# A change to a kernel

A Trainium2 kernel in Tile. Each change is traced through the code before it is run; then its result is given, and at the end why.

## The reference

~~~python
import math
import jax, jax.numpy as jnp
from jax import lax
import numpy as np
D_MODEL = 1024
BATCH = 1
SEQ = 2048
DEPTH = 1
GLA_HEADS = 4
GLA_DK = 64
GLA_DV = 128
GLA_QK_WIDTH = GLA_HEADS * GLA_DK
GLA_WIDTH = GLA_HEADS * GLA_DV
GATE_RANK = 16
GATE_NORMALIZER = 16.0
CHUNK = 64
CONV_WIDTH = D_MODEL // 2
CONV_GROUPS = 8
CONV_K = 3
MIX_WIDTH = GLA_WIDTH + CONV_WIDTH
D_FF = int(math.ceil(8 * D_MODEL / 3 / 256) * 256)
NORM_EPS = 1e-6
COL_Q = GLA_QK_WIDTH
COL_K = GLA_QK_WIDTH
COL_V = GLA_WIDTH
COL_G = GLA_WIDTH
COL_A = GATE_RANK
COL_CB = CONV_WIDTH
COL_CC = CONV_WIDTH
COL_CH = CONV_WIDTH
IN_COLS = COL_Q + COL_K + COL_V + COL_G + COL_A + COL_CB + COL_CC + COL_CH
kernel_name = "hymba_gla_shortconv_block"
def rmsnorm(x, g):
    xf = x.astype(jnp.float32)
    y = xf * lax.rsqrt(jnp.mean(xf * xf, axis=-1, keepdims=True) + NORM_EPS)
    return (y * g.astype(jnp.float32)).astype(x.dtype)
def gla_chunked(q, k, v, log_a):
    bsz, seq, heads, dk = q.shape
    dv = v.shape[-1]
    n_chunks = seq // CHUNK
    def to_chunks(t):
        return t.astype(jnp.float32).reshape(bsz, n_chunks, CHUNK, heads, t.shape[-1]).transpose(1, 0, 3, 2, 4)
    q, k, v, log_a = to_chunks(q), to_chunks(k), to_chunks(v), to_chunks(log_a)
    b = jnp.cumsum(log_a, axis=-2)
    b_last = b[..., -1:, :]
    q_i = q * jnp.exp(b)
    k_i = k * jnp.exp(-b)
    k_s = k * jnp.exp(b_last - b)
    causal = jnp.tril(jnp.ones((CHUNK, CHUNK), dtype=bool))
    scores = jnp.einsum('nbhck,nbhsk->nbhcs', q_i, k_i)
    scores = jnp.where(causal, scores, 0.0)
    o_intra = jnp.einsum('nbhcs,nbhsv->nbhcv', scores, v)
    chunk_kv = jnp.einsum('nbhsk,nbhsv->nbhkv', k_s, v)
    chunk_decay = jnp.exp(b_last[..., 0, :])
    def step(state, inp):
        dec, kv_c = inp
        return dec[..., None] * state + kv_c, state
    state0 = jnp.zeros((bsz, heads, dk, dv), jnp.float32)
    _, state_prev = lax.scan(step, state0, (chunk_decay, chunk_kv))
    o_inter = jnp.einsum('nbhck,nbhkv->nbhcv', q_i, state_prev)
    o = o_intra + o_inter
    return o.transpose(1, 0, 3, 2, 4).reshape(bsz, seq, heads, dv)
def causal_depthwise_conv(u, w):
    seq = u.shape[1]
    u_pad = jnp.pad(u, ((0, 0), (CONV_K - 1, 0), (0, 0)))
    y = w[0] * u_pad[:, 0:seq]
    for j in range(1, CONV_K):
        y = y + w[j] * u_pad[:, j:j + seq]
    return y
def setup_inputs(seed: int = 0) -> dict:
    key = jax.random.key(seed)
    ks = jax.random.split(key, 16)
    f32 = jnp.float32
    n = lambda k, shape, scale: (jax.random.normal(k, shape, f32) * scale)
    return {
        "x": n(ks[0], (BATCH, SEQ, D_MODEL), 1.0),
        "norm1_g": 1.0 + n(ks[1], (DEPTH, D_MODEL), 0.02),
        "w_in": n(ks[2], (DEPTH, D_MODEL, IN_COLS), D_MODEL ** -0.5),
        "w_gate_up": n(ks[3], (DEPTH, GATE_RANK, GLA_QK_WIDTH), GATE_RANK ** -0.5),
        "b_gate": n(ks[4], (DEPTH, GLA_QK_WIDTH), 0.01),
        "gla_norm_g": 1.0 + n(ks[5], (DEPTH, GLA_DV), 0.02),
        "conv_w": n(ks[6], (DEPTH, CONV_K, CONV_WIDTH), CONV_K ** -0.5),
        "w_out": n(ks[7], (DEPTH, MIX_WIDTH, D_MODEL), MIX_WIDTH ** -0.5),
        "norm2_g": 1.0 + n(ks[8], (DEPTH, D_MODEL), 0.02),
        "w_ffn_gate": n(ks[9], (DEPTH, D_MODEL, D_FF), D_MODEL ** -0.5),
        "w_ffn_up": n(ks[10], (DEPTH, D_MODEL, D_FF), D_MODEL ** -0.5),
        "w_ffn_down": n(ks[11], (DEPTH, D_FF, D_MODEL), D_FF ** -0.5),
        "norm_f_g": 1.0 + n(ks[12], (D_MODEL,), 0.02),
    }
def reference(x, norm1_g, w_in, w_gate_up, b_gate, gla_norm_g, conv_w, w_out,
              norm2_g, w_ffn_gate, w_ffn_up, w_ffn_down, norm_f_g):
    bsz, seq, _ = x.shape
    splits = np.cumsum([COL_Q, COL_K, COL_V, COL_G, COL_A, COL_CB, COL_CC])
    for l in range(DEPTH):
        h = rmsnorm(x, norm1_g[l])
        proj = h @ w_in[l]
        p_q, p_k, p_v, p_g, p_a, c_b, c_c, c_h = jnp.split(proj, splits, axis=-1)
        q = p_q.reshape(bsz, seq, GLA_HEADS, GLA_DK) * (GLA_DK ** -0.5)
        k = p_k.reshape(bsz, seq, GLA_HEADS, GLA_DK)
        v = p_v.reshape(bsz, seq, GLA_HEADS, GLA_DV)
        gate_logits = (p_a @ w_gate_up[l] + b_gate[l]).astype(jnp.float32)
        log_a = (jax.nn.log_sigmoid(gate_logits) / GATE_NORMALIZER).reshape(bsz, seq, GLA_HEADS, GLA_DK)
        o = gla_chunked(q, k, v, log_a)
        o = rmsnorm(o, gla_norm_g[l]).astype(x.dtype)
        o = o * jax.nn.silu(p_g.reshape(bsz, seq, GLA_HEADS, GLA_DV))
        o_gla = o.reshape(bsz, seq, GLA_WIDTH)
        u = c_c * c_h
        o_conv = c_b * causal_depthwise_conv(u, conv_w[l])
        mixed = jnp.concatenate([o_gla, o_conv], axis=-1) @ w_out[l]
        x = x + mixed
        h2 = rmsnorm(x, norm2_g[l])
        ffn = (jax.nn.silu(h2 @ w_ffn_gate[l]) * (h2 @ w_ffn_up[l])) @ w_ffn_down[l]
        x = x + ffn
    return rmsnorm(x, norm_f_g)
_drawn_inputs = setup_inputs
def setup_inputs(seed=0):
    import zlib
    import numpy as np
    out = dict(_drawn_inputs(seed))
    spreads = {}
    factors = {'b_gate': 8.0, 'gla_norm_g': 6.834, 'norm2_g': 4.98, 'norm_f_g': 2.887}
    for name, (base, spread) in spreads.items():
        noise = np.random.default_rng([zlib.crc32(name.encode()), seed]).standard_normal(out[name].shape)
        drawn = base * np.exp(spread * noise) if base else spread * noise
        out[name] = __import__('jax').numpy.asarray(drawn.astype(out[name].dtype))
    for name, factor in factors.items():
        out[name] = (out[name] * factor).astype(out[name].dtype)
    return out
~~~

## The kernel

This version passes the check below. Parts that the changes do not touch are left out, as marked.

~~~python
from contextlib import ExitStack, contextmanager
from collections import deque
from functools import partial
from itertools import chain
import concourse.bass as bass
import concourse.tile as tile
from concourse import mybir
from concourse._compat import with_exitstack
from concourse.masks import make_identity
F32 = mybir.dt.float32
F32R = mybir.dt.float32r
U32 = mybir.dt.uint32
# ... lines 13 to 16 left out
DRAM = bass.MemoryType.DRAM
P = 128
D = 1024
SEQ = 2048
PB = 512
NB = SEQ // PB
KD = D // P
PT = PB // P
HEADS = 4
# ... lines 26 to 32 left out
PRODUCTS = [
    ("A11", "B11"), ("S1", "T1"), ("S2", "T2"), ("A12", "B21"),
    ("S3", "T3"), ("S4", "B22"), ("A22", "T4"),
]
LATER = ("B21", "T3", "B22", "T4")
WHOLE = ("T3", "B22", "T4")
# ... lines 39 to 41 left out
def tile_hymba_block(ctx, tc, x, xt, win, wa, wgu, wout, wffn, wdown, wdown_first, small, out):
    nc = tc.nc
    act, dve, pool, pe = nc.scalar, nc.vector, nc.gpsimd, nc.tensor
    def pool_of(name, bufs, **kw):
        return ctx.enter_context(tc.tile_pool(name=name, bufs=bufs, **kw))
# ... lines 47 to 50 left out
    tp = pool_of("tp", 9)
    tiny = pool_of("tiny", 2)
    ps = pool_of("ps", 8, space=PSUM)
    dram = pool_of("dram", 1, space=DRAM)
    mixing = ExitStack()
    mixer = mixing.enter_context(tc.tile_pool(name="mixer", bufs=1))
    mtiny = mixing.enter_context(tc.tile_pool(name="mtiny", bufs=2))
    bx = [mixing.enter_context(tc.tile_pool(name="bx", bufs=11)), None]
# ... lines 59 to 78 left out
    scores = mixer.tile([P, HEADS, P], F32, name="scores")
# ... lines 80 to 84 left out
    def scratch(name, n):
        return [
            [dram.tile([P, PB], F32, name=f"{name}{b}_{i}") for i in range(n)] for b in range(NB)
        ]
    def made_ahead(name, n):
        return dram.tile([P, PB] if n in WHOLE else [P, 2, PB], F32, name=name)
    s_kq, s_d, s_v, s_g = scratch("sk", 4), scratch("sd", 2), scratch("sv", 4), scratch("sg", 4)
    s_x1 = scratch("sx", KD)
    parts = [[], [], [2], [2]]
    s_mix = scratch("sm", 4)
    s_pair = {
# ... lines 96 to 101 stand in the diff
            for k in range(4)
        ]
        for n in ("T1", "T2", "T3", "T4")
    }
    s_act = [
        [
            {
                n: made_ahead(f"sa{half}_{m}_{n}", n)
                for n in ("B11", "B12", "B21", "B22", "T1", "T2", "T3", "T4")
            }
            for m in range(NF // 2)
        ]
        for half in range(2)
    ]
    s_h2 = {n: [dram.tile([P, PB], F32, name=f"sf{n}_{k}") for k in range(4)] for n in LATER}
# ... lines 117 to 126 left out
    def tt(name):
        return tp.tile([P, PB], F32, name=name, tag="t")
    def bt(name, shape=(P, PB)):
        return bx[0].tile(list(shape), F32, name=name, tag="b")
    def load(dst, src):
        return nc.sync.dma_start(dst, src)
    def store(dst, src):
        return nc.sync.dma_start(dst, src)
    last_hi, last_lo, raw_loads, last_exp = [], [], [], []
    last_out = []
    unit_splits, unsplit, held, last_plus, with_marks = [], [], [], [], []
    all_plus = []
    @contextmanager
    def behind(marks):
        with ExitStack() as stack:
            for m in marks:
                stack.enter_context(tc.issue_after(m.ins))
            yield
    tails, late, ordered = {}, [], []
    def queued(eng, issue):
        with behind([tails[eng]] if eng in tails else []):
            tails[eng] = issue()
        return tails[eng]
    def catch_up():
        while late:
            last_lo[:] = [queued(dve, late.pop(0))]
    def split_in_order(src, hi, lo, gain=None):
        scale = 1.0 if gain is None else gain
        last_hi[:] = [queued(act, lambda: act.activation(hi, src, AF.Copy, scale=scale))]
        catch_up()
        top = hi.bitcast(F32)
        if gain is None:
            late.append(lambda: dve.tensor_tensor(lo, src, top, ALU.subtract))
        else:
            late.append(
                lambda: dve.scalar_tensor_tensor(lo, src, gain, top, ALU.mult, ALU.subtract)
            )
    def split(src, hi, lo):
        if ordered:
            return split_in_order(src, hi, lo)
        last_hi[:] = [act.activation(hi, src, AF.Copy)]
        last_lo[:] = [dve.tensor_tensor(lo, src, hi.bitcast(F32), ALU.subtract)]
        return last_lo[0]
# ... lines 170 to 174 left out
    def newton(y, v, l, y0):
        dve.tensor_tensor(l, y0, y0, ALU.mult)
        dve.scalar_tensor_tensor(l, l, -0.5, v, ALU.mult, ALU.mult)
        dve.scalar_tensor_tensor(y, l, 1.5, y0, ALU.add, ALU.mult)
    def column_rstd(ssq, n, rb=None):
        rb = ssq if rb is None else rb
        tot = bank("tot")
        pe.matmul(tot[:], ones[:], ssq[:], start=True, stop=True)
        finish_rstd(rb, tot, n)
        return rb
    def position_rstd(n, rbs, *sums):
        s, rb = bank("rs"), bank("rb_ps")
        tot, v, l = [s[:, i * PT : (i + 1) * PT] for i in range(3)]
        y = tiny.tile([P, PT], F32, name="py", tag="py")[:]
        for t in range(PT):
            for i, ssq in enumerate(sums):
# ... lines 191 to 194 left out
        dve.tensor_scalar(v, tot, 1.0 / n, EPS, ALU.mult, ALU.add)
        rsqrt_by_exponent(v, l, y)
        rep = bt("rep", (P, PT, P))
        last_rep[:] = [
            dve.tensor_copy(rep[:], y.rearrange("p (t c) -> p t c", c=1).to_broadcast([P, PT, P]))
        ]
        yield
        for t in range(PT):
            pe.transpose(rb[:, t * P : (t + 1) * P], rep[:, t, :], ident[:])
        rbs.append(rb)
    def rsqrt_by_exponent(v, l, y):
        li = l.bitcast(I32)
        dve.tensor_scalar(li, v.bitcast(I32), 1, None, ALU.arith_shift_right)
        dve.tensor_scalar(y.bitcast(I32), li, -1, 0x5F3759DF, ALU.mult, ALU.add)
        for _ in range(3):
            dve.tensor_tensor(l, v, y, ALU.mult)
            dve.scalar_tensor_tensor(l, l, -0.5, y, ALU.mult, ALU.mult)
            dve.scalar_tensor_tensor(y, l, 1.5, y, ALU.add, ALU.mult)
    last_rep = []
    def finish_rstd(v, tot, n, rb=None):
        l, y0 = bt("l"), bt("y0")
        act.activation(l[:], tot[:], AF.Ln, bias=eps[:], scale=1.0 / n)
        last_exp[:] = [act.activation(y0[:], l[:], AF.Exp, scale=-0.5)]
# ... lines 218 to 224 stand in the diff
                next(background[0])
                return
            except StopIteration:
                background.pop(0)
    def tick():
        pace[0] += 1
        if ordered:
            return
        if pace[0] % 2 == 0 or hurry:
            step()
            if steady and pace[0] % 4 == 0:
# ... lines 236 to 243 stand in the diff
        for other in others:
            for _ in other:
                yield
                if next(one, True) is None:
                    yield
        yield from one
    def unhurried():
        hurry.clear()
        steady.append(True)
        yield
    def pause(n):
        for _ in range(n):
            yield
    def hastened(steps, n):
        hasty.append(True)
        for i, _ in enumerate(steps):
# ... lines 260 to 265 stand in the diff
        with_marks.clear()
        steady.clear()
    def drain_background(until=lambda: False):
        while background and not until():
            step()
    def split_op(src):
        o = opp.tile([P, 2, PB], F32R, name="op", tag="op")
        split(src, o[:, 0, :], o[:, 1, :])
        return o
    def no_operands():
        return {b: [] for _, b in PRODUCTS}
    def combine(src, g, rb, put):
        order = [kj for k in range(4) for kj in ((k, 0), (k, 1), (k + 4, 1), (k + 4, 0))]
        ahead, made = deque(), deque()
        def fetch():
            if order:
                k, j = order.pop(0)
                h = bt("h")
                load(h[:], src(k, j))
                ahead.append((k, j, h))
        def quad():
            k, j, h = ahead.popleft()
            fetch()
            with behind(last_plus if with_marks else []):
                return scaled(col(g + k), rb[j], h)
        def keep(*args):
            made.append(args)
            if not with_marks:
                put(*made.popleft())
        def kept():
            while made:
                with behind(last_out + last_plus):
                    put(*made.popleft())
        def subtract(y, a, b):
            with behind(last_plus if with_marks else []):
                dve.tensor_tensor(y, a, b, ALU.subtract)
        fetch()
        fetch()
        for k in range(4):
            kept()
            b11 = quad()
            keep("B11", k, b11)
            yield
            kept()
            b12, t1 = quad(), bt("t1")
            subtract(t1[:], b12[:], b11[:])
            keep("T1", k, t1)
            yield
            kept()
            b22 = quad()
            subtract(t1[:], b22[:], t1[:])
            keep("T2", k, t1)
            yield
            kept()
            subtract(b12[:], b22[:], b12[:])
            keep("T3", k, b12)
            yield
            kept()
            b21 = quad()
            keep("B21", k, b21)
            yield
            kept()
            subtract(t1[:], b21[:], t1[:])
            keep("T4", k, t1)
            yield
            kept()
            keep("B22", k, b22)
# ... lines 333 to 335 left out
    def weight_quarter(src):
        n = src.shape[-1] if len(src.shape) == 2 else PB
        if halves:
            h = halves.pop()
        else:
            h = wqp.tile([P, 2, PB], F32R, name="wq", tag="wq")
            if n == PB // 2:
                halves.append(h[:, :, n:])
            h = h[:, :, 0:n]
        hi, lo = h[:, 0, :], h[:, 1, :]
        if len(src.shape) == 3:
            hi, lo = [y.rearrange("p (k c) -> p k c", c=P) for y in (hi, lo)]
        split(src, hi, lo)
        catch_up()
        return h
    def raw_weights(src):
# ... lines 352 to 354 left out
        raw_loads.append(load(raw, src))
        return raw
    def unit_weights(src, raw=None, between=()):
        between = iter(between)
        def others():
            for job in next(between, ()):
                job()
        s1 = rawp.tile([P, PB], F32, name="s1", tag="s1", bufs=1)
        if src is None:
            a11, a12, a22, a21 = raw
            s1 = s1.rearrange("p (k c) -> p k c", c=P)
        else:
            raw = raw_weights(src) if raw is None else raw
# ... lines 368 to 375 left out
        mix(s1, a21, a22, ALU.add)
        mix(a21, a11, a21, ALU.subtract)
        mix(a11, s1, a11, ALU.subtract)
# ... lines 379 to 386 left out
        mix(a12, a12, a11, ALU.subtract)
# ... lines 388 to 390 left out
        halves.clear()
        return w
    def weights_in_step(src, w, after):
        raw = raw_weights(src)
        a11, a12, a22, a21 = [raw[:, i, :] for i in range(4)]
        s1 = rawp.tile([P, PB], F32, name="s1", tag="s1", bufs=1)[:]
        w["A11"] = weight_quarter(a11)
        with behind([all_plus[-after]]):
            dve.tensor_tensor(s1, a21, a22, ALU.add)
            dve.tensor_tensor(a21, a11, a21, ALU.subtract)
            dve.tensor_tensor(a11, s1, a11, ALU.subtract)
# ... lines 402 to 404 left out
        with behind(last_out + last_plus):
            w["S3"] = weight_quarter(a21)
            dve.tensor_tensor(a12, a12, a11, ALU.subtract)
        yield
        with behind(last_out + last_plus):
            w["S4"] = weight_quarter(a12)
        yield
        with behind(last_out + last_plus):
# ... lines 413 to 422 left out
    def unit(src, ops, into=None, onto=None, raw=None, between=(), rest=None, after=None, midway=None):
# ... lines 424 to 434 left out
        def mul(i, o=None):
            first = o is None
# ... lines 437 to 509 left out
    def row_stats(b):
        ssq = mtiny.tile([P, PT, 2], F32, name="ssq", tag="ssq")
        def fetch(t):
            xs = [bt("xn") for _ in range(2)]
            for e, xn in enumerate(xs):
                r0 = b * PB + t * P
                load(xn[:], x[r0 : r0 + P, e * PB : (e + 1) * PB])
            return xs
# ... lines 518 to 542 left out
    def opening():
# ... lines 544 to 551 left out
            squares[b] = mtiny.tile([P, PT, 2], F32, name="ssq", tag="ssq")
# ... lines 553 to 648 left out
        def turn(rep, mark):
            rb = bank("rb_ps")
            with behind([mark]):
                for t in range(PT):
                    done = pe.transpose(rb[:, t * P : (t + 1) * P], rep[:, t, :], ident[:])
# ... lines 654 to 663 left out
        ops = no_operands()
# ... lines 665 to 675 left out
        def made(n):
# ... lines 677 to 698 left out
        for _ in range(12):
            pe.matmul(warm[:, 0:P], ones[:], ones[:], start=True, stop=True)
        turned(0)
        for _ in range(9):
# ... lines 703 to 732 left out
        rb_ps, done = turn(rep, mark)
# ... lines 734 to 762 left out
        rb1, done = turn(rep, mark)
# ... lines 764 to 791 left out
        for _ in gates:
            pass
        catch_up()
        steps = gate(0, ops, mark)
# ... lines 796 to 809 left out
    def scaled(g, rb, h, into=None):
        y = h if into is None else into
        dve.scalar_tensor_tensor(y[:], h[:], g, rb[:], ALU.mult, ALU.mult)
        return y
    def gate_weights():
        raw = bt("wa", (P, KD, 32))
        load(raw[:], wa)
# ... lines 817 to 819 left out
        with behind(unit_splits):
            split(r0, top[:, :, 2, :], top[:, :, 3, :])
            split(r0, top[:, :, 4, :], top[:, :, 5, :])
            split(r1, low[:, :, 2, :], low[:, :, 3, :])
        yield
    def h1_ahead():
        def put(n, k, h):
            if n in WHOLE:
                store(s_h1[n][k][:], h[:])
                return
            hi, lo = [bx[0].tile([P, PB], F32R, name=e, tag="b") for e in ("hi", "lo")]
            split(h[:], hi[:], lo[:])
            for e, y in enumerate((hi, lo)):
                store(s_h1[n][k][:, e, :], y[:].bitcast(F32))
        for b in (2, 3):
            rb = []
            yield from rows_rstd(squares[b][:, :, 0], rb)
            rbs[b] = rb[0]
        yield from combine(lambda k, j: xt[2 + j, :, k, :], C_G1, (rbs[2], rbs[3]), put)
    def load_pairs(src):
        ops = no_operands()
        for _, n in PRODUCTS:
# ... lines 842 to 845 left out
    def load_undivided(src):
        o = opp.tile([P, 2, PB], F32R, name="op", tag="op")
        load(o[:, 1, :].bitcast(F32), src[:])
        return o
    def load_whole(src):
        o = load_undivided(src)
        split(o[:, 1, :].bitcast(F32), o[:, 0, :], o[:, 1, :])
        return o
    def load_pair(src):
        o = opp.tile([P, 2, PB], F32R, name="op", tag="op")
        load(o[:].bitcast(F32), src[:])
        return o
    def second_factor():
# ... lines 859 to 862 left out
        dve.tensor_tensor(
            wgu_sb[low, :], factor[low, 0:256], wgu_sb[low, :].bitcast(F32), ALU.subtract
        )
    def gate(half, ops, mark=None):
        a = bank("a_ps")
        names = "B11", "T1", "B21", "B22"
        with behind([mark] if mark else []):
            for n in names:
                for k in range(4):
                    q = {"B11": 3 * k + 1, "T1": 3 * k, "B21": 2 * k + 13, "B22": 2 * k + 12}[n]
                    w = wa_sb[:, 32 * q : 32 * q + P]
                    for e in range(2):
                        pe.matmul(
                            a[:], w, ops[n][k][:, e, :],
                            start=(n, k, e) == ("B11", 0, 0),
                            stop=n == "B22" and k == 3 and e == 1, skip_group_check=True,
                        )
        if mark:
            yield
        stacks = []
        if half == 0:
            second_factor()
        for j in range(2):
            stack = bx[0].tile([96, PB], F32R, name="a_sb", tag="b")
            r, low = [slice(32 * n, 32 * n + 32) for n in (j, 1 - j)]
            with behind(held):
                act.activation(stack[r, :], a[r, :], AF.Copy)
                act.activation(stack[64:96, :], a[r, :], AF.Copy)
                dve.tensor_tensor(stack[low, :], a[r, :], stack[r, :].bitcast(F32), ALU.subtract)
            stacks.append(stack)
        yield
        for j in range(2):
            small = decays[2 * half + j] = [
                mtiny.tile([P, 2, PT], F32, name=n, tag=n, bufs=4) for n in ("em", "dn", "el")
            ]
            for i in range(2):
                z = bank("z")
                pe.matmul(
                    z[:], wgu_sb[:, i * P : (i + 1) * P], stacks[j][:], start=True, stop=True
                )
                forget_gate(2 * half + j, i, z, *small)
                yield
    def forget_gate(b, i, z, em, dn, el):
        bg = col(C_BG + i)
        t1, t2 = bt("g1"), bt("g2")
        act.activation(t1[:], z[:], AF.Abs, bias=bg)
        act.activation(t2[:], z[:], AF.Relu, bias=minus_bg[:, i : i + 1], scale=-1.0)
        act.activation(t1[:], t1[:], AF.Exp, scale=-1.0)
        act.activation(t1[:], t1[:], AF.Ln, bias=one_t)
        dve.scalar_tensor_tensor(t2[:], t2[:], -1.0, t1[:], ALU.mult, ALU.subtract)
        for t in range(PT):
            s = slice(t * P, (t + 1) * P)
            dve.tensor_tensor_scan(t1[:, s], ones[:], t2[:, s], 0.0, ALU.mult, ALU.add)
        bs = t1.rearrange("p (a b) -> p a b", b=P)
        dd = t2.rearrange("p (a b) -> p a b", b=P)
        act.activation(em[:, i, :], bs[:, :, 63], AF.Exp, scale=1.0 / 16.0)
        dve.tensor_tensor(dd, bs, bs[:, :, 63:64].to_broadcast([P, PT, P]), ALU.subtract)
        act.activation(el[:, i, :], dd[:, :, P - 1], AF.Exp, scale=1.0 / 16.0)
        dve.tensor_tensor(dn[:, i, :], em[:, i, :], el[:, i, :], ALU.mult)
        store(s_d[b][i][:], t2[:])
    def in_proj(half, ops, raw=None, between=(), rest=None):
# ... lines 924 to 929 left out
        for dst, i0 in ((s_kq, 0), (s_kq, 2), (s_v, 0), (s_v, 2)):
            if half == 0 and dst is s_kq:
                continue
            for r, j, c, p in next(units):
                store(dst[2 * half + j][i0 + r][:], settled(c, p)[:])
        for i0 in (0, 2):
            for r, j, c, p in next(units):
                store(s_g[2 * half + j][i0 + r][:], silu(c, p)[:])
        if half:
            background.append(hastened(gla_half(half), 12))
        for i0 in (0, 2):
            cc = {(r, j): settled(c, p) for r, j, c, p in next(units)}
            ch = {(r, j): c for r, j, c, _ in next(units)}
            for r in range(2):
                i = i0 + r
                left = halo[:, i, :]
                for j in range(2):
                    s = tp.tile([P, PB + 2], F32, name="u", tag="t")
                    dve.tensor_tensor(s[:, 2:], ch[r, j][:], cc[r, j][:], ALU.mult)
                    act.activation(s[:, 0:2], left, AF.Copy)
                    left = s[:, PB : PB + 2]
                    y = cc[r, j]
                    act.activation(y[:], s[:, 0:PB], AF.Copy, scale=col(C_CW + i))
                    for n in (1, 2):
                        dve.scalar_tensor_tensor(
                            y[:], s[:, n : n + PB], col(C_CW + 4 * n + i), y[:], ALU.mult, ALU.add
                        )
                if half == 0:
                    act.activation(halo[:, i, :], left, AF.Copy)
            made = {}
# ... lines 960 to 970 stand in the diff
            tables = act.preload_act_table_set("natural_log_exp_and_others")
        fetched = gla_fetch(*chunks[0])
        yield
        if half:
            yield
        with tc.issue_after(tables.ins):
            cur = gla_scaled(*fetched)
        yield
        o = None
        for n, (b, t) in enumerate(chunks):
            s = gla_scores(b, t, *cur)
            yield
            if n + 1 < len(chunks):
# ... lines 984 to 989 stand in the diff
            yield
        yield from gla_finish(b, t, *o)
        done.add((b, t))
        yield
    decays = {}
    done = set()
    def gla_fetch(b, t):
        s = slice(t * P, (t + 1) * P)
        kq, e, vt, g = [bt(n, (P, 4, P)) for n in ("kq", "ee", "vt", "gt")]
        for dst, src in ((kq, s_kq[b]), (e[:, 2:4, :], s_d[b]), (vt, s_v[b]), (g, s_g[b])):
            for i, r in enumerate(src):
                load(dst[:, i, :], r[:, s])
# ... lines 1002 to 1010 left out
    def gla_scores(b, t, kq, kt, v, g):
# ... lines 1012 to 1022 left out
        v_ps = ps.tile([P, HEADS, P], F32, name="v_ps", tag="mm")
        for h in range(HEADS):
# ... lines 1025 to 1032 left out
    def gla_outputs(b, t, kq, kt, v, g):
        first = b == 0 and t == 0
        _, dn, el = decays[b]
        o = [ps.tile([P, 2, P], F32, name="o_ps", tag="mm") for _ in range(2)]
        for i in range(2):
            for e in range(2):
                h = 2 * i + e
                pe.matmul(
                    o[e][:, i, :], scores[:, h, :], v[:, h, :], start=i == 0, stop=first,
                    skip_group_check=True,
                )
        for i in range(0 if first else 2):
# ... lines 1045 to 1050 left out
        if b < NB - 1 or t < PT - 1:
# ... lines 1052 to 1058 left out
            for i in range(2):
                last = el[:, i, t : t + 1]
                if first:
                    dve.tensor_scalar(state[i][:], kv[:, i, :], last, None, ALU.mult)
                else:
                    kvs = mtiny.tile([P, P], F32, name="kvs", tag="kvs", bufs=1)
                    dve.tensor_scalar(kvs[:], kv[:, i, :], last, None, ALU.mult)
                    dve.scalar_tensor_tensor(
                        state[i][:], state[i][:], dn[:, i, t : t + 1], kvs[:], ALU.mult, ALU.add
                    )
        ssq, l, y0 = [mtiny.tile([P, HEADS], F32, name=n, tag=n) for n in ("hsq", "hl", "hy")]
        sq = mtiny.tile([P, P], F32, name="sq", tag="rep")
        for h in range(HEADS):
# ... lines 1072 to 1074 left out
        dve.tensor_scalar(ssq[:], ssq[:], 1.0 / P, EPS, ALU.mult, ALU.add)
        rsqrt(ssq[:], ssq[:], l[:], y0[:])
        osb = bt("osb", (P, HEADS, P))
# ... lines 1078 to 1084 left out
    def gla_finish(b, t, osb, g):
        ot = ps.tile([P, HEADS, P], F32, name="ot", tag="mm")
        for h in range(HEADS):
# ... lines 1088 to 1090 left out
        if b < 2:
            store(s_gla[b][:, :, t * P : (t + 1) * P], osb[:])
            return
        with behind(last_out + last_plus):
            split(osb[:], g[:].bitcast(F32R), osb[:].bitcast(F32R))
        for e, y in enumerate((g, osb)):
            store(s_gla[b][:, :, e, t * P : (t + 1) * P], y[:])
    def plain_weights(src, n):
        raw = rawp.tile([P, 4, PB], F32, name="raw", tag="raw")
        load(raw[:, 0:n, :], src)
        for i in (n // 2 + i if i < n // 2 else i - n // 2 for i in range(n)):
            h = weight_quarter(raw[:, i, :])
            for k in range(4):
                yield h[:, 0, k * P : (k + 1) * P], h[:, 1, k * P : (k + 1) * P]
    def sum_squares(ssq, y, first):
        if first:
            act.activation(ssq[:], y, AF.Square)
        else:
# ... lines 1109 to 1166 stand in the diff
            ops[n] = [(load_pair if paired else load_undivided)(p) for p in src[n]]
            if not paired:
                undivided[n] = ops[n]
        return ops
    def residual(d0):
        y = {}
        for i, (r, j) in enumerate(((0, 0), (1, 1), (0, 1), (1, 0))):
            if d0 or i > 1:
# ... lines 1175 to 1181 stand in the diff
        def fetch(d0):
            onto[d0] = residual(d0)
        ssq = [
            tiny.tile([P, PB], F32, name=f"ssx{j}", tag=f"ssx{j}", bufs=1) for j in range(2)
        ]
        for d0 in range(0, KD, 2):
            raw = raw_weights(wout[d0 // 2]).rearrange("p a (b e c) -> p (a b) e c", e=2, c=P)
            quads = [raw[:, 4 * h : 4 * h + 4, e, :] for e, h in ((0, 1), (0, 0), (1, 0), (1, 1))]
            more = partial(fetch, d0 + 2) if d0 + 2 < KD else None
# ... lines 1191 to 1204 stand in the diff
        ssq, half = [], 1
        ws = chain.from_iterable(plain_weights(wout[u], 4) for u in range(4))
        for d0 in range(0, KD, 2):
            o = {(e, j): bank() for e in range(2) for j in range(2)}
            for n, k in enumerate(LATE_HEADS):
                for e in range(2):
                    wh, wl = next(ws)
                    for j in range(2):
                        m = ops[k][j]
                        pe.matmul(o[e, j][:], wh, m[:, 0, :], start=n == 0, stop=False)
                        pe.matmul(o[e, j][:], wh, m[:, 1, :], start=False, stop=False)
# ... lines 1216 to 1219 left out
                if n == 3:
                    ys = {}
                    for e in range(2):
                        for j in range(2):
                            ys[e, j] = tt("y")
                            load(ys[e, j][:], xt[2 * half + j, :, d0 + e, :])
                for _ in range(1 if d0 == KD - 2 else 2):
                    next(rest if d0 == KD - 2 else ahead, None)
                tick()
            if d0 == 0:
                ssq += [
                    tiny.tile([P, PB], F32, name=f"ssx{j}", tag=f"ssx{j}", bufs=1)
                    for j in range(2)
                ]
            for e in range(2):
                for j in range(2):
                    b, dt = 2 * half + j, d0 + e
                    y = ys[e, j]
                    dve.tensor_tensor(y[:], y[:], o[e, j][:], ALU.add)
                    store(s_x1[b][dt][:], y[:])
                    sum_squares(ssq[j], y[:], dt == 0)
        return ssq
    def h2_first(ssq, ops):
        for _ in range(6):
            yield
        rb = []
        for j in range(2):
            rb.append(tiny.tile([P, PB], F32, name="rb2", tag="rb"))
            column_rstd(ssq[j], D, rb[j])
# ... lines 1249 to 1251 left out
        def put(n, k, h):
            if n in LATER:
                store(s_h2[n][k][:], h[:])
            else:
                ops[n].append(split_op(h[:]))
        yield from combine(lambda k, j: s_x1[j][k][:], C_G2, rb, put)
    def h2_rest(ops):
        hs = deque()
        order = [(n, k) for n in LATER[:-1] for k in range(4)]
        def fetch():
            if order:
                n, k = order.pop(0)
                h = bt("h")
                load(h[:], s_h2[n][k][:])
                hs.append((n, h))
        for _ in range(4):
            fetch()
        while hs:
            for _ in range(2):
                n, h = hs.popleft()
                ops[n].append(split_op(h[:]))
                fetch()
            yield
        for k in range(4):
            o = opp.tile([P, 2, PB], F32R, name="op", tag="op")
            whole = o[:, 1, :].bitcast(F32)
            load(whole, s_h2[LATER[-1]][k][:])
            ops[LATER[-1]].append(o)
            unsplit.append((whole, o))
    def h2_ahead(ssq):
        rb = []
        for j in range(2):
            yield
            yield from position_rstd(D, rb, ssq[j])
            yield
        def put(n, k, h):
            if n in WHOLE:
                store(s_h2p[n][k][:], h[:])
            else:
                store_split(s_h2p[n][k], h)
        yield from combine(lambda k, j: s_x1[2 + j][k][:], C_G2, rb, put)
    def load_h2():
        ops, loads = no_operands(), raw_loads[-2]
        for _, n in PRODUCTS:
            for k in range(4):
                with tc.issue_after(loads.ins):
                    o = (load_whole if n in WHOLE else load_pair)(s_h2p[n][k])
                ops[n].append(o)
        return ops
    def ffn_up(half, ops):
        for m in range(NF // 2):
            first = half == 1 and m == 0
            us = unit(wffn[2 * m], ops, after=3 if first else None)
            sg = {(r, j): silu(c, p) for r, j, c, p in us}
            for r, j, c, _ in unit(wffn[2 * m + 1], ops, after=2 if first else None):
                s = sg[r, j]
                dve.tensor_tensor(s[:], c[:], s[:], ALU.mult)
            b11, b12, b21, b22 = [sg[r, j] for r in range(2) for j in range(2)]
            t1, t2, t3, t4 = [bt(n) for n in ("t1", "t2", "t3", "t4")]
            for y, p, q in ((t1, b12, b11), (t2, b22, t1), (t3, b22, b12), (t4, b21, t2)):
                dve.tensor_tensor(y[:], p[:], q[:], ALU.subtract)
            values = [("B11", b11), ("B21", b21), ("B22", b22)]
            if half == 1 and m >= LAST_GROUP:
                values.append(("B12", b12))
            values += [("T1", t1), ("T2", t2), ("T3", t3), ("T4", t4)]
            background.insert(0, split_later(s_act[half][m], values))
    def split_later(dst, values):
        for n, y in values:
            if n in WHOLE:
                store(dst[n][:], y[:])
        for n, y in values:
            if n not in WHOLE:
                store_split(dst[n], y)
                yield
    def store_split(dst, y):
        o = bx[1].tile([P, 2, PB], F32R, name="so", tag="so")
        split(y[:], o[:, 0, :], o[:, 1, :])
        store(dst[:], o[:].bitcast(F32))
    def act_op(half, m, n):
        return (load_whole if n in WHOLE else load_pair)(s_act[half][m][n])
    def ffn_down(half):
        y, early = {}, {}
        def group_op(m, n):
            return early.pop((m, n)) if (m, n) in early else act_op(half, m, n)
        for u, m0 in enumerate(GROUPS):
# ... lines 1337 to 1347 left out
            if last and half:
                begun = set()
                ssq = [
                    tiny.tile([P, PB], F32, name=f"ssx{j}", tag=f"ssx{j}", bufs=1) for j in range(2)
                ]
            for d0 in range(0, KD, 2):
# ... lines 1354 to 1387 left out
    def finish_later(half):
        for j in range(2):
            ssq = tiny.tile([P, PB], F32, name="ssx0", tag="ssx0", bufs=1)
# ... lines 1391 to 1396 left out
            rb = []
# ... lines 1398 to 1404 left out
    def last_unit(src, ops, b12, y, ssq):
# ... lines 1406 to 1421 left out
        def add_up(part, q, first=True, last=True):
            _, c0, n = parts[part]
            if first:
                totals[part] = bank("rs")
            tot = totals[part]
            with behind([order[pe]]):
                for t in range(n // P):
                    c = c0 + t * P
                    order[pe] = pe.matmul(
                        tot[:, t : t + 1], q[:, c : c + P], one_t,
                        start=first and t == 0, stop=last, skip_group_check=True,
                    )
        def factors(part, *between):
            n = parts[part][2] // P
            tot = totals[part]
            v, y0 = [tiny.tile([P, PT], F32, name="py", tag="py")[:, 0:n] for _ in range(2)]
            l = tot[:, PT : PT + n]
            between = iter(between)
            then(dve, lambda: dve.tensor_scalar(v, tot[:, 0:n], 1.0 / D, EPS, ALU.mult, ALU.add))
# ... lines 1441 to 1446 left out
            then(dve, lambda: dve.scalar_tensor_tensor(v, l, 1.5, y0, ALU.add, ALU.mult))
            rep = reps[part] = bt("rep", (P, PT, P))
# ... lines 1449 to 1453 left out
        def spread(part, copied=True):
            rb = rbs[part] = bank("rb_ps")
            j, _, n = parts[part]
            with behind([order[pe]]):
                for t in range(n // P):
                    order[pe] = pe.transpose(
                        rb[:, t * P : (t + 1) * P], reps[part][:, t, :], ident[:]
# ... lines 1461 to 1467 left out
        def scale(part, d, eng, queue):
            j, _, n = parts[part]
            by = rbs[part][:, 0:n] if eng is dve else copies[part]
            yy = y[d, j][:, sl(part)]
            then(eng, lambda: eng.tensor_tensor(yy, yy, by, ALU.mult))
            with behind([order[act]] if queue is nc.scalar else []):
                queue.dma_start(out[2 + j, :, d, sl(part)], yy)
        def columns_of(part, r, mid=None):
            j, _, n = parts[part]
            o = bank()
            for i in range(2):
                p = columns[j][i]
                if i and mid is not None:
                    mid()
                with behind([order[pe]] if pe in order else []):
                    for k in range(len(b12)):
                        cs = slice(k * P, (k + 1) * P)
                        wq = w[2 * r + i]
                        for wi, xi in ((0, 0), (0, 1), (1, 0)):
                            order[pe] = pe.matmul(
                                o[:, 0:n], wq[:, wi, cs], p[k][:, xi, sl(part)],
                                start=i == 0 and k == 0 and wi + xi == 0,
                                stop=i == 1 and k == len(b12) - 1 and wi == 1,
# ... lines 1491 to 1493 left out
        def taken(part, r, o):
# ... lines 1495 to 1498 left out
            then(dve, lambda: dve.tensor_tensor(yy, o[:, 0:n], yy, ALU.add))
# ... lines 1500 to 1502 left out
        def summed(part, r, eng):
            j, _, n = parts[part]
            s = sl(part)
            then(
                eng,
                lambda: eng.tensor_tensor(ssq[j][:, s], ssq[j][:, s], q[j, r][:, s], ALU.add),
# ... lines 1509 to 1514 left out
        q = {(j, r): tt("q") for j in range(2) for r in range(2)}
# ... lines 1516 to 1542 left out
        add_up("p1", q[1, 0], first=False, last=False)
# ... lines 1544 to 1548 left out
        add_up("p1", q[1, 1], first=False)
# ... lines 1550 to 1555 left out
            scale("p1", d, pool, ac)
        for d in range(5):
            scale("p1", d, dve, ac if d % 2 else sp)
    act.preload_act_table_set("natural_log_exp_and_others")
    ops, raw, between, steps, rest = opening()
    hurry.append(True)
    background.extend(
        [
            in_turn(steps, row_stats(2), row_stats(3)), unhurried(), h1_paced(),
        ]
    )
# ... lines 1567 to 1575 stand in the diff
    ssq = out_proj_in_sevens(residual(0), mix_operands())
    drain_background(lambda: (3, PT - 1) in done)
    h2 = no_operands()
    ssq = out_proj(build_mix(), h2_first(ssq, h2), h2_rest(h2))
    ahead.append(h2_ahead(ssq))
    mixing.close()
    bx[:] = [
        ctx.enter_context(tc.tile_pool(name=n, bufs=bufs, reuse_waits="tile"))
        for n, bufs in (("fx", 11), ("fo", 3))
    ]
    for half in range(2):
# ... lines 1587 to 1589 left out
    for _ in ahead[0]:
        pass
_INS = ["x", "xt", "win", "wa", "wgu", "wout", "wffn", "wdown", "wdown_first", "small"]
_OUTS = [((NB, P, KD, PB), "float32")]
def _layout(i):
# ... lines 1595 to 1600 left out
    def tiles(m, c0):
        return m[:, c0 : c0 + P].reshape(-1, P, P)
    def unit(m, c0, c1):
        t0, t1 = tiles(m, c0), tiles(m, c1)
        quads = [t0[:4], t0[4:], t1[4:], t1[:4]]
        return np.stack(quads).transpose(2, 0, 1, 3).reshape(P, 4, PB)
    win = [unit(w, s, s + P) for s in (k, q, v, v + 256, g, g + 256)]
    for i0 in (0, 256):
        win += [unit(w, s + i0, s + i0 + P) for s in (cc, ch, cb)]
# ... lines 1610 to 1617 left out
    def stream(m, n, group):
        t = np.stack([tiles(m, d * P) for d in range(KD)])
# ... lines 1620 to 1622 left out
    def down(m0, n):
        us = []
        for d0 in range(0, KD, 2):
            t0, t1 = [tiles(wd, (d0 + e) * P)[2 * m0 : 2 * (m0 + n)] for e in range(2)]
            us.append(np.stack([t0[0::2], t0[1::2], t1[1::2], t1[0::2]]))
# ... lines 1628 to 1638 left out
    return {
        "x": c(x),
        "xt": c(x.reshape(NB, PB, KD, P).transpose(0, 3, 2, 1)),
# ... lines 1642 to 1650 left out
def kernel(**inputs):
# ... lines 1652 to 1654 left out
    from concourse import mybir as _mybir
    from concourse.bass_utils import run_bass_kernel_spmd as _run
# ... lines 1657 to 1659 left out
    for name in _INS:
        a = given[name]
        arrays[f"in_{name}_dram"] = a
        args.append(
            nc.dram_tensor(
# ... lines 1665 to 1667 left out
    for i, (shape, dtype) in enumerate(_OUTS):
        dt = _mybir.dt.from_np(_np.dtype(dtype))
        args.append(nc.dram_tensor(f"out_{i}_dram", shape, dt, kind="ExternalOutput").ap())
# ... lines 1671 to 1675 left out
~~~

## The check

Each version is built for the chip and then run in the instruction-level simulator with its race detector on. The run must end, and the outputs must be finite and agree with the reference within bounds. A version can fail by a data race, a semaphore race, a deadlock, NaN or inf, wrong values, a read of memory that it has not written, or a refusal by the build. The simulator fills memory that was never written with NaN and refuses most reads of bytes that still belong to an earlier tile. Tile gives a tile its slot at its first write; tiles of one tag take their slots in the order in which the code first writes them, while other ready work may be reordered; a deadlock over slots is found when the kernel is built. The race detector takes semaphore waits and drains, with what follows from them, as order. Queue order serves between TensorE's matmuls and transposes, except in the row-tile case below; on another engine it does not order a compute instruction's write after an earlier compute instruction's read, whatever the distance. It also counts as data races, when nothing orders them, two engines on one PSUM bank and 32-partition quadrant, reads included; two matmuls from different row tiles of one tiling mode into one bank and quadrant; and two Pool instructions in which different Q7 cores both read or both write the same 16 partitions, the cores being counted from each operand's start partition. A wait on an engine's compute instruction covers its earlier compute instructions. Most reads of SBUF or PSUM bytes last written under another tensor's name are refused, padding included.

## Change 1, to the kernel above

~~~diff
--- before.py
+++ after.py
@@ -96,6 +96,7 @@
         n: [dram.tile([P, 2, PB], F32, name=f"sp{n}_{k}") for k in range(4)] for n in ("B11", "T1")
     }
     s_gla = [dram.tile([P, HEADS] + parts[b] + [PB], F32, name=f"sgla{b}") for b in range(NB)]
+    s_whole = [dram.tile([P, PB], F32, name=f"sw{k}") for k in range(4)]
     s_diff = {
         n: [
             dram.tile([P, 2, PB] if n == "T2" else [P, PB], F32, name=f"sd{n}_{k}")
@@ -218,7 +219,7 @@
         dve.tensor_scalar(v[:], tot[:], 1.0 / n, EPS, ALU.mult, ALU.add)
         newton((v if rb is None else rb)[:], v[:], l[:], y0[:])
     background = []
-    pace, ahead, hurry, steady, hasty, pairs = [0], [], [], [], [], []
+    pace, ahead, hurry, steady, hasty = [0], [], [], [], []
     def step():
         while background:
             try:
@@ -236,8 +237,6 @@
                 step()
         elif hasty and pace[0] % 4 == 3:
             step()
-        elif pairs and pace[0] % 4 == 1:
-            next(pairs[0], None)
         elif ahead and pace[0] % 4 == 1:
             next(ahead[0], None)
     def in_turn(one, *others):
@@ -260,6 +259,7 @@
             if i == n:
                 hasty.clear()
             yield
+        hasty.clear()
     def h1_paced():
         with_marks.append(True)
         yield from h1_ahead()
@@ -960,11 +960,19 @@
             for r, j, c, _ in next(units):
                 y = made[r, j] = cc[r, j]
                 dve.tensor_tensor(y[:], c[:], y[:], ALU.mult)
-                store(s_mix[2 * half + j][i0 + r][:], y[:])
                 if half == 0 and (r, 1 - j) in made:
                     t1 = tt("t1")
-                    dve.tensor_tensor(t1[:], made[r, 1][:], made[r, 0][:], ALU.subtract)
+                    dve.tensor_tensor(t1[:], made[r, 0][:], made[r, 1][:], ALU.subtract)
                     store(s_diff["T1"][i0 + r][:], t1[:])
+                    store_pair(s_pair["T1"][i0 + r], t1)
+                    store_pair(s_pair["B11"][i0 + r], made[r, 1])
+                if half or j == 0:
+                    store(s_mix[2 * half + j][i0 + r][:], y[:])
+    def store_pair(dst, y):
+        hi = tp.tile([P, PB], F32R, name="hi", tag="t")
+        split(y[:], hi[:], y[:].bitcast(F32R))
+        for e, p in enumerate((hi[:].bitcast(F32), y[:])):
+            store(dst[:, e, :], p)
     def gla_half(half):
         chunks = [(b, t) for b in (2 * half, 2 * half + 1) for t in range(PT)]
         with tc.issue_after(last_silu[0].ins):
@@ -984,6 +992,7 @@
                 fetched = gla_fetch(*chunks[n + 1])
             if o is not None:
                 yield from gla_finish(*chunks[n - 1], *o)
+                done.add(chunks[n - 1])
             o = gla_outputs(b, t, *s)
             if n + 1 < len(chunks):
                 cur = gla_scaled(*fetched)
@@ -1109,58 +1118,53 @@
             q = tt("q")
             act.activation(q[:], y, AF.Square)
             dve.tensor_tensor(ssq[:], ssq[:], q[:], ALU.add)
-    def mix_differences():
-        hurry.append(True)
-        def fetch(k):
-            tiles = []
-            for src in (s_mix[1][k][:], s_gla[1][:, k], s_diff["T1"][k][:], s_gla[0][:, k]):
-                tiles.append(bt("h"))
-                load(tiles[-1][:], src)
-            return tiles
-        def subtract(y, a, b):
-            with behind(last_plus):
-                dve.tensor_tensor(y[:], a[:], b[:], ALU.subtract)
-        tiles = fetch(0)
-        yield
+    def mixes_within(attention):
+        made = mixes_early()
+        for _ in attention:
+            yield
+            if (0, PT - 1) in done and next(made, True) is None:
+                yield
+        yield from made
+        yield from mixes_late()
+        done.add("mixes")
+    def mixed_tile(name, i):
+        tag = ("ssx0", "ssx1", "rb", "rb")[i]
+        return tiny.tile([P, PB], F32, name=name, tag=tag, bufs=1 if i < 2 else 2)
+    def mix_tiles(srcs, first=0):
+        tiles = [mixed_tile("mx", first + i) for i in range(len(srcs))]
+        for y, src in zip(tiles, srcs):
+            load(y[:], src)
+        return tiles
+    def subtract(y, a, b):
+        with behind(last_plus):
+            dve.tensor_tensor(y[:], a[:], b[:], ALU.subtract)
+    def mixes_early():
         for k in range(4):
-            b12, b22, t1, b21 = tiles
+            t1, b22, b12 = mix_tiles((s_diff["T1"][k][:], s_gla[0][:, k], s_mix[0][k][:]))
+            yield
             subtract(b12, b22, b12)
             store(s_diff["T3"][k][:], b12[:])
             subtract(b22, b22, t1)
-            if k < 3:
-                tiles = fetch(k + 1)
-            yield
-            subtract(b21, b21, b22)
-            store(s_diff["T4"][k][:], b21[:])
-            hi = bx[0].tile([P, PB], F32R, name="hi", tag="b")
+            store(s_whole[k][:], b22[:])
+            hi, lo = mixed_tile("hi", 3), t1
             with behind(last_out + last_plus):
-                split(b22[:], hi[:], b22[:].bitcast(F32R))
-            for e, p in enumerate((hi, b22)):
-                store(s_diff["T2"][k][:, e, :], p[:].bitcast(F32))
-            yield
-        hurry.clear()
-        done.add("mixes")
-    def hurried(steps):
-        hurry.append(True)
-        yield from steps
-        hurry.clear()
-    def early_pairs():
-        for n, sources in (("B11", s_mix[0]), ("T1", s_diff["T1"])):
-            for k in range(4):
-                h = tt("h")
-                load(h[:], sources[k][:])
-                yield
-                hi = tp.tile([P, PB], F32R, name="hi", tag="t")
-                with behind(last_out + last_plus):
-                    split(h[:], hi[:], h[:].bitcast(F32R))
-                for e, p in enumerate((hi, h)):
-                    store(s_pair[n][k][:, e, :], p[:].bitcast(F32))
-                yield
+                split(b22[:], hi[:].bitcast(F32R), lo[:].bitcast(F32R))
+            for e, y in enumerate((hi, lo)):
+                store(s_diff["T2"][k][:, e, :], y[:])
+            yield
+    def mixes_late():
+        for k in (0, 2):
+            pairs = [
+                mix_tiles((s_whole[k + i][:], s_gla[1][:, k + i]), 2 * i) for i in range(2)
+            ]
+            yield
+            for i, (t2, b21) in enumerate(pairs):
+                subtract(t2, b21, t2)
+                store(s_diff["T4"][k + i][:], t2[:])
+            yield
     def mix_operands():
-        for _ in pairs.pop():
-            pass
-        src = {"B21": [s_gla[0][:, k] for k in range(4)]}
-        src.update({"B22": [s_gla[1][:, k] for k in range(4)], **s_diff, **s_pair})
+        src = {"B21": [s_gla[1][:, k] for k in range(4)]}
+        src.update({"B22": [s_gla[0][:, k] for k in range(4)], **s_diff, **s_pair})
         ops = no_operands()
         for _, n in PRODUCTS:
             paired = n in ("B11", "T1", "T2")
@@ -1175,7 +1179,7 @@
                 y[r, j] = tt("y")
             else:
                 y[r, j] = tiny.tile([P, PB], F32, name="y", tag="rb")
-            load(y[r, j][:], xt[j, :, d0 + r, :])
+            load(y[r, j][:], xt[1 - j, :, d0 + r, :])
         return y
     def out_proj_in_sevens(first, ops):
         onto = {0: first}
@@ -1191,14 +1195,14 @@
             unit(None, ops, onto=onto[d0], raw=quads, midway=more)
             for r, j in ((0, 0), (1, 1), (0, 1), (1, 0)):
                 y = onto[d0][r, j]
-                store(s_x1[j][d0 + r][:], y[:])
-                sum_squares(ssq[j], y[:], d0 == 0 and r == j)
+                store(s_x1[1 - j][d0 + r][:], y[:])
+                sum_squares(ssq[1 - j], y[:], d0 == 0 and r == j)
         return ssq
     def build_mix():
         def pair(b, k):
             if k < HEADS:
                 return load_pair(s_gla[b][:, k])
-            with behind([all_plus[-4]]):
+            with behind([all_plus[-4]] if k < HEADS + 2 else last_out + last_plus):
                 return load_whole(s_mix[b][k - HEADS])
         return {k: [pair(2 + j, k) for j in range(2)] for k in LATE_HEADS}
     def out_proj(ops, ahead, rest):
@@ -1567,9 +1571,8 @@
     in_proj(0, ops, raw, between, rest)
     drain_background()
     ops = load_pairs(s_h1)
-    pairs.append(early_pairs())
     background.extend(
-        [pause(3), hurried(gate(1, ops)), hastened(gla_half(0), 20), mix_differences()]
+        [pause(3), hastened(chain(gate(1, ops), mixes_within(gla_half(0))), 70)]
     )
     in_proj(1, ops)
     drain_background(lambda: "mixes" in done)
~~~

### Trace

1. Hunks in order.
- `s_whole`: four new DRAM tiles [P, PB].
- `pairs` list and its branch in `tick` go.
- `hastened` also clears `hasty` at its end.
- `in_proj` conv tail: T1 has its sign turned, `store_pair` writes `s_pair` from tag "t" tiles, and `s_mix[1]` is no longer stored.
- `gla_half`: `done` gains each finished chunk.
- `mix_differences`, `hurried`, `early_pairs` go; `mixes_within`, `mixes_early`, `mixes_late` come, on tiny tags "ssx0", "ssx1", "rb".
- `mix_operands`: B21 and B22 swap blocks.
- `residual`, `s_x1`, `ssq`: index `1 - j`.
- `build_mix`: another issue mark for some loads.
- Driver: one `hastened(chain(...), 70)`.

2. Algebra. Does the column swap hold everywhere? Column 0 is now block 1, column 1 block 0. B11 is `made[r, 1]` and B12 is `made[r, 0]`, so T1 = B12 − B11 is `made[r, 0] - made[r, 1]`, as written. The identities used by `ffn_up` are t2 = b22 − t1, t3 = b22 − b12, t4 = b21 − t2. `mixes_early` has b22 = `s_gla[0]`, b12 = `s_mix[0]`, and gives T3 = b22 − b12 and T2 = b22 − t1. `mixes_late` does `subtract(t2, b21, t2)` with b21 = `s_gla[1]`. All agree, and `mix_operands` names B21 and B22 likewise.

3. The result side. `residual` loads `xt[1 - j]`, and results go to `s_x1[1 - j]`. `h2_first` reads `s_x1[j]` with `ssq[j]`, by real block. In the loop (0,0),(1,1),(0,1),(1,0) the `first` flag `d0 == 0 and r == j` is true on the first two trips, which touch `ssq[1]` then `ssq[0]`; each is initialised before it is added to. Consistent.

4. The conv tail, half 0. The printed tail only requires both j of one r; whichever comes second triggers.
- Trigger with j = 1: t1 reads both, is stored to `s_diff["T1"]`, then `store_pair` splits t1 in place; B11 is split in place in y itself, after which `if half or j == 0` is false, so the ruined y is not stored. `s_mix[0]` was stored on the earlier j = 0 trip.
- Trigger with j = 0: `made[r, 1]` is ruined, but y is `made[r, 0]`, stored intact.
Does anyone read `s_mix[1]`? `build_mix` reads `s_mix[2 + j]`; `mixes_early` reads `s_mix[0]`. No printed reader remains. Never-written DRAM tiles already occur: `s_act` B12 of half 0 is never put in `values`.

5. In-place split: `split(y[:], hi[:], y[:].bitcast(F32R))` writes hi on ACT from y, then DVE writes y − hi over y. The ACT read, the store of t1 and the subtract that read `made[r, 1]` all precede it in code, and Tile tracks write-after-read. Exact overlap on a two-source op is one element for one element; the shifted-overlap hazard the Trainium skill's VectorE page describes belongs to single-source two-port modes. Both stores use F32 views of equal shape [P, PB].
If `ordered` were still set, the lo write would be put off past the store. The lines clearing it are left out, but `tick` returns early while it is set. The passing `gate_weights` and `h1_ahead` also call `split` and store or use its result without `catch_up`, in the background that `tick` drives. So `ordered` being set this late has no printed support.

6. Tag "t" slots, 9. At the first trigger: four cc tiles, t1, hi, hi, making seven; the "u" tiles have had their last use in the y sums and the halo copy. Each later tile waits only for the stores and last reads of earlier ones, whose inputs are all written earlier, so no ring is formed. Any tag "t" tiles inside `unit` are in left-out lines.

7. When does `mixes_early` start? `made` is only a generator until `(0, PT - 1) in done`. chunks[3] is (0, 3); at n = 4 `gla_finish` has traced its store to `s_gla[0]`, then `done.add(chunks[3])`. The loads of `s_gla[0][:, k]` thus come after all four column stores in code, and get their read-after-write waits. `s_diff["T1"]` and `s_mix[0]` come from `in_proj(0)`. `mixes_late` comes after attention is exhausted, so chunk (1, 3) is stored as well, and `s_whole[k]` is written by the exhausted `made`. No read of unwritten DRAM.

8. Tiny tiles, k = 0: t1 in ssx0, b22 in ssx1, b12 and hi in the two "rb" slots. T3 is stored from b12; b22 becomes T2 and goes to `s_whole`; ACT writes hi from b22; DVE writes lo over t1, whose last reader was the subtract. hi and lo go to `s_diff["T2"][k]`, e = 0 and 1. k = 1: the load of t1 waits for the lo store of k = 0, ssx1 for the readers of b22, "rb" for the T3 or hi store. Every wait points to earlier code. k = 3 is alike. Late, k = 0: ssx0, ssx1, rb, rb; k = 2 waits for the T4 stores and subtracts.

9. Could another owner hold those tags across this? In the printed lines "rb" and "ssx" appear elsewhere in `residual`, `out_proj_in_sevens`, `h2_first`, `out_proj`, `ffn_down` and `finish_later`, all traced after `drain_background(lambda: "mixes" in done)`. The rstd tiles for h1 end with `drain_background()` before `load_pairs`. `residual(0)` takes two "rb" tiles after the last mix tile, in code order. Shape and bufs agree with the existing calls (1, 1 and the pool's 2), so no space is added.

10. Pacing. `pause(3)` falls through into the next generator in one `step`, so the gate's first trip occurs at the same tick as before, and operand readiness for `gate(1, ops)` does not move. After it, steps are rarer than under `hurry`; only interleaving shifts. `gla_half(1)` is appended to `background` and runs strictly behind, so the state recurrence and `scores` keep their order. `mixes_within` adds "mixes" before it ends, so the drain stops. `hasty.clear()` at the end precedes the next `append`. If 70 exceeds the number of steps, the new clear covers it.

11. Names and marks. `mix_operands` no longer pops `pairs`, and no printed use is left; `chain` is imported. `build_mix` puts some splits behind `last_out + last_plus`; those marks are instructions already traced, so the no-sync edges run forward and by themselves cannot close a ring. In half 1, `last_plus` is consumed by the same `behind` idiom. The removed `early_pairs` took only its own stores away; its consumers read `s_pair`, now written in step 4 with all four indices `i0 + r`, i0 in {0, 2}.

12. Engines: new work is loads and stores on SP, splits on ACT and DVE, SBUF only. No PSUM, no Pool instruction, no new matmul. Cross-engine order is Tile's.

13. Weighing. The riskiest access is the in-place split of `made[r, 1]` beside the `s_mix` store, closed by `if half or j == 0`; next is the early read of `s_gla[0]`, closed by `done.add(chunks[n - 1])` standing after `gla_finish`. No fault was found; what remains is slot pressure in left-out lines. The forecast is that the version passes.

Verdict before the run: it passes the check (chance of passing: 86 in 100).

### Result

The version passed the check. It also gave the right result on a Trainium2 chip.

## Why change 1 passed

A near version gave wrong values:

~~~text
output 0 (1, 2048, 1024): relative error 6.944e-01 (under 2e-2 is asked for); farthest at (0, 600, 343): 7.431593418121338 for -11.055004119873047
~~~

From that version to this one:

~~~diff
--- before.py
+++ after.py
@@ -1160,5 +1160,5 @@
             yield
             for i, (t2, b21) in enumerate(pairs):
-                subtract(t2, t2, b21)
+                subtract(t2, b21, t2)
                 store(s_diff["T4"][k + i][:], t2[:])
             yield
~~~

One place where this change breaks is the sign of T4. The change swaps the two column blocks and rebuilds every difference, so each must again match the identities that `ffn_up` writes out for the same products: t1 = b12 − b11, t2 = b22 − t1, t3 = b22 − b12, t4 = b21 − t2. In `mixes_late` the pair `(t2, b21)` holds `s_whole`, which is T2, and `s_gla[1]`, which is B21. `subtract(y, a, b)` computes a − b, so `subtract(t2, b21, t2)` stores B21 − T2.

The near version differs only there: `subtract(t2, t2, b21)` stores T2 − B21. The `("A22", "T4")` product then enters with its sign turned. Nothing races and nothing is unwritten, so the run ends with finite values and a relative error of 6.944e-01.

The farthest position, 600, lies in block 1 (512 to 1023). With `xt[1 - j]` and `s_x1[1 - j]` that block is column 0, the column that B11 and B21 belong to; that the fault sits in one column only is likely, since the combining lines are left out. The deciding rule comes from the code: the factor's sign must match the fixed combination in `unit`. Beside it, the in-place split is safe because `if half or j == 0` never stores the ruined tile.

The trace in hindsight. Step 5 gives `gate_weights` as a background caller without `catch_up`, and that is not supported: no printed line puts it in `background`, and `opening` runs `for _ in gates:` to its end and then calls `catch_up()`, with what `gates` holds left out. Of the two examples in that step only `h1_ahead` carries the point. Step 2 decided the case: it set `subtract(t2, b21, t2)` against t4 = b21 − t2, the line whose reversal fails in the near run. Step 13 ranked the in-place split as the riskiest access; the near run shows the operand order of T4 to be at least as fragile, and step 2 had closed it. Recounted: chunks[3] is (0, 3) and is marked at n = 4; the early tiles use ssx0, ssx1 and two rb slots; cc, t1 and two hi tiles make seven of nine, provided that `settled`, which is left out, takes the cc tiles from tag "t". Steps 5, 6 and 11 rested partly on left-out lines: the clearing of `ordered`, tag "t" tiles inside `unit`, and the marks. The pass settles those doubts for this build and simulator run, and the chip gave the right result.

To carry over. When a change swaps the blocks of a Strassen-like product and rebuilds its differences, check each subtraction's operand order against the identities used elsewhere for the same products, and follow the swap through the loads, stores and sums of the result.
